# A change to a kernel

A Trainium2 kernel in raw Bass. Each change is traced through the code before it is run; then its result is given, and at the end why.

## The inputs

From the reference program:

~~~python
D_MODEL = 1024
BATCH = 1
SEQ = 256
DEPTH = 1
D_MIX = D_MODEL
HEAD_DIM = 64
D_RWKV = D_MIX // 2
D_NSA = D_MIX - D_RWKV
RWKV_HEADS = D_RWKV // HEAD_DIM
NSA_Q_HEADS = D_NSA // HEAD_DIM
NSA_KV_HEADS = 2
NSA_GROUP = NSA_Q_HEADS // NSA_KV_HEADS
D_KV = NSA_KV_HEADS * HEAD_DIM
LORA_W = 64
LORA_A = 64
LORA_G = 128
RWKV_SIZES = (D_RWKV, D_RWKV, D_RWKV, LORA_W, LORA_A, LORA_G)
N_RWKV_COLS = sum(RWKV_SIZES)
CMP_BLOCK = 32
CMP_STRIDE = 16
CMP_HIDDEN = 256
SEL_BLOCK = 64
SEL_TOPK = 16
WINDOW = 512
Q_BLOCK = 128
NSA_SIZES = (D_NSA, D_KV, D_KV, D_KV, D_KV, D_KV, D_KV, 3 * NSA_Q_HEADS)
N_NSA_COLS = sum(NSA_SIZES)
N_IN = N_RWKV_COLS + N_NSA_COLS
D_FF = -(-8 * D_MODEL // (3 * 256)) * 256
NORM_EPS = 1e-6
GN_EPS = 64e-5
NEG = -1e30
BIG = 1e30
DEPTH_2 = 2
EPS = 1e-6
BLOCK_Q = 128
D_FF_2 = 2816
GLA_HEADS = 4
GLA_DK = 64
GLA_DV = 128
GLA_GATE_RANK = 16
GLA_GATE_NORMALIZER = 16.0
GLA_CHUNK = 64
FOX_HEADS = 8
FOX_DH = 64
DSA_HEADS = 16
DSA_DH = 64
def setup_inputs(seed=0):
    out = dict(first_inputs(seed))
    for name, value in second_inputs(seed + 1).items():
        if name != "x":
            out[name + "_2"] = value
    return out
def setup_inputs(seed=0):
    import zlib
    import numpy as np
    out = dict(_drawn_inputs(seed))
    spreads = {}
    factors = {'rwkv_k_k': 2.725,
     'rwkv_lnx_w': 2.933,
     'rwkv_lnx_b': 4.095,
     'nsa_pe_k': 5.528,
     'gla_b_gate_2': 5.475,
     'gla_norm_g_2': 3.893,
     'mla_kv_norm_g_2': 8.0,
     'final_norm_g_2': 2.73}
    for name, (base, spread) in spreads.items():
        noise = np.random.default_rng([zlib.crc32(name.encode()), seed]).standard_normal(out[name].shape)
        drawn = base * np.exp(spread * noise) if base else spread * noise
        out[name] = __import__('jax').numpy.asarray(drawn.astype(out[name].dtype))
    for name, factor in factors.items():
        out[name] = (out[name] * factor).astype(out[name].dtype)
    return out
~~~

## The kernel

This version passes the check below. Parts that the changes do not touch are left out, as marked.

~~~python
from contextlib import ExitStack
import numpy as np
import concourse.bass as bass
from concourse import mybir
F32 = mybir.dt.float32
F32R = mybir.dt.float32r
U8 = mybir.dt.uint8
ALU = mybir.AluOpType
ACT = mybir.ActivationFunctionType
AX = mybir.AxisListType
P = 128
T, D = 256, 1024
# ... lines 13 to 15 left out
HD = 64
# ... lines 17 to 19 left out
LEVELS = 7
# ... lines 21 to 24 left out
         ("ffn2", FC), ("ffn3", FC), ("odd_in", 5), ("uk_uv", 2), ("odd_out", 3), ("ffn4", FC)]
BASE = {}
NSLOTS = 0
for _name, _n in SLOTS:
# ... lines 29 to 35 stand in the diff
          ("pe_k", 16), ("pe_v", 16), ("t5", 16), ("t5_onehot", 384), ("alibi", 256), ("alibi_cmp", 2 * 16),
          ("any_ok", 2), ("causal", 256), ("causal_r", 256)]
COL = {}
NCONST = 0
# ... lines 40 to 42 left out
MASKS = 512 + 2 * LEVELS * P
IN_ITEMS = ([("col", 0), ("col", 1)] + [("col", b) for b in range(2, 6)] + [("zw", j) for j in range(4)]
            + [("za", j) for j in range(4)] + [("g", j) for j in range(4)] + [("col", b) for b in range(6, 22)]
            + [("tok", 0), ("tok", 1), ("gate", 0)])
EVEN_ITEMS = ([("small", 0)] + [("col", b) for b in range(4)] + [("gz", 0), ("gz", 1)]
              + [("tok", t, n) for n in range(3) for t in range(TT)] + [("col", b) for b in range(12, 24)])
GLA_AFTER = {("col", 12): 0, ("col", 13): 1, ("col", 14): 2}
# ... lines 50 to 61 left out
def build(nc, x_in, wstream, gains, consts_in, masks_in, scratch, out):
    ctx = ExitStack()
    with ctx:
        at = {}
# ... lines 66 to 68 left out
        def over(name, shape, under, skip=0):
            return nc.alloc_sbuf_tensor_at(name, shape, F32R, offset=at[under] + 4 * skip)
        names = ("x0_loaded x1_loaded first_loaded consts_loaded masks_loaded masks_ready gain0 gain1 land0 land1 "
# ... lines 72 to 78 stand in the diff
                 "gates_ready gates_ps gate_tok S_ps max_ready p_ready pT_ps npT_ev pT_ev0 pT_ev1 o_ps o_ready oT_ps gk_ab gk_cs "
                 "gla_k go_ready f_ps gla_ready c_ss c_rs c_n c_ps c_ev w_ps w_ev dbias_ready idx_ps idx_relu idx_acc sel_ready t5_ps t5_sb t5_out "
                 "t5_in stored").split()
# ... lines 82 to 92 left out
        msk = sb("msk", [P, MASKS], U8)
        small = sb("small", [P, 256])
        WK = 20480
        wk = sb("wk", [P, WK])
        ps = [ctx.enter_context(nc.psum_tensor(f"ps{i}", [P, 512], F32)) for i in range(8)]
        def C(name, lo=0, hi=None):
            o, n = COL[name]
            return cst[:, o + lo:o + (n if hi is None else hi)]
        def W(off, *shape):
            n = int(np.prod(shape))
            a = wk[:, off:off + n]
            if len(shape) == 2:
                a = a.rearrange("p (a b) -> p a b", b=shape[1])
            if len(shape) == 3:
                a = a.rearrange("p (a b c) -> p a b c", b=shape[1], c=shape[2])
            return a
# ... lines 109 to 132 left out
        pr, pk, pv = W(0, 4, T), W(1024, 4, T), W(2048, 4, T)
        gg, kk, kp = W(3072, 4, T), W(4096, 4, T), W(1024, 4, T)
        sgm, agm = xn[:, 0, :].rearrange("p (a b) -> p a b", b=T), xn[:, 1, :].rearrange("p (a b) -> p a b", b=T)
        ytok = W(5120, TT, 512)
        tmp = W(5120, 4, T)
# ... lines 138 to 143 left out
        raw = W(14336, 4, 257)
        Pb = W(16384, 2, 512)
        csp = W(16384, 4, T)
        lora = W(17408, 2, T)
# ... lines 148 to 153 left out
        A_PAIRS = {("tok", 0): 0, ("tok", 1): 1, ("gate", 0): 2}
        A_COMPRESS = {1: 3, 7: 4, 13: 5, 19: 6, 25: 7}
        bktok = yT[:, 4:8, :].rearrange("p (w c) n -> p w (c n)", w=2)
# ... lines 157 to 162 stand in the diff
        hid = sb("hid", [P, 2, 2, 48])
        kcT = sb("kcT", [P, 2, 16])
        vc = sb("vc", [16, 2, HD])
# ... lines 166 to 180 left out
        def att_units(kind):
            units = []
            for t in range(TT):
                K, tk = P * (t + 1), slice(t * P, (t + 1) * P)
                if kind == "nsa":
                    for b in range(3):
                        for h in range(8):
                            g, slope = h // 4, 2.0 ** -(h + 1)
                            u = dict(q=qT[:, h % 4, tk], scale=slope)
# ... lines 190 to 197 left out
                if kind == "fox":
                    for h in range(8):
                        units.insert(2 * h + t, dict(
                            q=fqT[:, h // 2, tk], k=fkT[h // 4][:, h // 2 % 2, h % 2, 0:K], K=K, scale=1.0,
                            v=[evtok[:, kt, 512 + h * HD:512 + (h + 1) * HD] for kt in range(t + 1)],
                            dist=fbias[t][:, h, :]))
                if kind == "dsa":
                    for h in range(16):
                        units.append(dict(q=oqT[:, h // 2, tk], k=khT[h % 2][:, h // 2, 0:K], K=K, scale=1.0,
# ... lines 207 to 248 left out
        for n, it in enumerate(EVEN_ITEMS):
            if it[0] == "col":
# ... lines 251 to 253 left out
        for n, it in enumerate(ODD_ITEMS):
# ... lines 255 to 266 left out
        for k, items in (("in", IN_ITEMS), ("even", EVEN_ITEMS), ("odd", ODD_ITEMS)):
            for n in range(len(items)):
                late = n - {"in": len(items), "even": EVEN_ITEMS.index(("col", 12)), "odd": ODD_ITEMS.index(("q", 4))}[k]
# ... lines 270 to 272 left out
        def fox_steps(it):
            if it[0] == "col" and it[1] >= FOX_FROM:
# ... lines 275 to 277 left out
        PIECES = [[(0, 1, 3, 0), (1, 1, 6, 5), None], [("heads", 4, 7, 7), ("heads", 6, 8, 7), None],
# ... lines 279 to 298 left out
        def _(sp):
            for t in range(TT):
                sp.dma_start(x[:, t, :], x_in[t * P:(t + 1) * P, :]).then_inc(s[f"x{t}_loaded"], 16)
            for i in range(RING):
# ... lines 303 to 309 stand in the diff
                    sp.wait_ge(s[f"free{j}"], r + 1)
                    sp.dma_start(ring[:, j, :],
                                 wstream[bass.ds(r * RING + (RING + j), 1)].rearrange("a p n -> p (a n)")
                                 ).then_inc(s[f"land{j}"], 16)
            for i in range(RING * (rounds + 1), NSLOTS):
                sp.wait_ge(s[f"free{i % RING}"], i // RING)
                sp.dma_start(ring[:, i % RING, :], wstream[i]).then_inc(s[f"land{i % RING}"], 16)
            for t in range(TT):
                for half in range(2):
                    sp.wait_ge(s[("out0_ready", "out1_ready")[t]], half + 1)
                    sp.dma_start(out[t * P:(t + 1) * P, half * 512:(half + 1) * 512],
                                 x[:, t, half * 512:(half + 1) * 512]).then_inc(s["stored"], 16)
            sp.wait_ge(s["stored"], 16 * 2 * TT)
# ... lines 323 to 325 left out
        def _(pe):
            def land(i):
                pe.wait_ge(s[f"land{i % RING}"], 16 * (i // RING + 1))
            def mm(o, l, r, start=True, stop=True):
                return pe.matmul(o, l, r, start=start, stop=stop, skip_group_check=True)
# ... lines 331 to 438 left out
            def piece(o, j):
# ... lines 440 to 442 left out
                if o == 1:
                    if j == 0:
                        pe.wait_ge(s["item_ev"], IB["even"] + EVEN_ITEMS.index(("col", 11 + 1)))
# ... lines 446 to 452 left out
                if o == 2:
                    pe.wait_ge(s["item_ev"], IB["odd"] + len(ODD_ITEMS))
# ... lines 455 to 511 left out
            def item(q):
                if BANK_BEFORE[q]:
                    pe.wait_ge(s["item_ev"], BANK_BEFORE[q])
# ... lines 515 to 540 left out
            def freed(n, i):
                pe.wait_ge(s["item_ps"], n)
                pe.sem_inc(s[f"free{i % RING}"], 1)
            def w_in():
                b = BASE["w_in"]
                for n, it in enumerate(IN_ITEMS):
                    q = IB["in"] + n
                    bank = item(q)
                    if it[0] == "col":
                        last = col_split("in", bank, it[1], None if n else 0)
                    elif it[0] in ("zw", "za", "g"):
                        if it == ("zw", 0):
                            pe.wait_ge(s["consts_loaded"], 16)
                            pe.wait_ge(s["lora_in"], 3)
# ... lines 555 to 561 left out
                            for m, (a, p) in enumerate(PASSES):
                                last = mm(bank[0:24, 0:T], w_gate[a][:, 24 * k:24 * k + 24], uT_r[p][:, k, :],
                                          k == 0 and m == 0, k == KC - 1 and m == 2)
                    last.then_inc(s["item_ps"], 1)
# ... lines 566 to 575 stand in the diff
                            last = mm(ps[2 + c // 2][:, (c % 2) * T:(c % 2 + 1) * T], C("pair_ones"), tmp[:, c, :])
                        last.then_inc(s["bon_ps"], 1)
                    if it == ("col", 16):
                        pe.wait_ge(s["shift_ready"], 14)
                        for t in range(TT):
                            rwkv_tok(ps[t], pv, t)
# ... lines 582 to 587 left out
            def rwkv_A(p):
                t, c, k = p // 4, p % 4, p // 2
                tk = slice(t * P, (t + 1) * P)
# ... lines 591 to 596 left out
                rows_ = [slice(HD * h, HD * (h + 1)) for h in range(2)]
# ... lines 598 to 606 left out
            def rwkv():
# ... lines 608 to 729 left out
            def gla_T(t):
                pe.wait_ge(s["yn_ready"], 2 + t + 1)
                pe.wait_ge(s["item_ev"], IB["even"] + len(EVEN_ITEMS) - 2 + t)
# ... lines 733 to 735 left out
            def compress():
                b = BASE["cmp_w1"]
                pe.wait_ge(s["cmp_z"], 2)
                pe.wait_ge(s["item_ev"], IB["in"] + len(IN_ITEMS))
# ... lines 740 to 776 left out
            def fox(i):
                units, b = UN["fox"], UB["fox"]
                n = len(units)
                if i < n:
                    u, a = b + i, units[i]
                    pe.wait_ge(s["item_ev"], IB["even"] + EVEN_ITEMS.index(("col", 13 + 2 * (i // 4))) + 1)
# ... lines 783 to 805 left out
            def dsa(i):
                units, b = UN["dsa"], UB["dsa"]
                n = len(units)
                if i < n:
                    u, a = b + i, units[i]
                    if i < 16:
                        pe.wait_ge(s["item_ev"], IB["odd"] + ODD_ITEMS.index(("kh", i // 2)) + 1)
# ... lines 813 to 833 left out
            def even_in():
                b = BASE["even_in"]
                for n, it in enumerate(EVEN_ITEMS):
# ... lines 837 to 844 left out
                    elif it[0] == "gz":
                        if it[1] == 0:
                            pe.wait_ge(s["item_ev"], IB["even"] + 1)
# ... lines 848 to 854 left out
                    last.then_inc(s["item_ps"], 1)
# ... lines 856 to 887 left out
            def gla(stage):
# ... lines 889 to 894 left out
                if stage == 1:
                    pe.wait_ge(s["item_ev"], IB["even"] + EVEN_ITEMS.index(("col", 12)))
# ... lines 897 to 905 left out
            def odd_in():
                b = BASE["odd_in"]
                b_ukv = BASE["uk_uv"]
                def idx(m):
# ... lines 910 to 912 left out
                    if m == 0:
                        pe.wait_ge(s["item_ev"], IB["odd"] + ODD_ITEMS.index(("qi", 3)) + 1)
                    mm(ps[m % 2][:, 0:P * (t + 1)], qiT[:, h // 2, t * P:(t + 1) * P],
                       kiT[:, h % 2, 0:P * (t + 1)]).then_inc(s["idx_ps"], 1)
                for n, it in enumerate(ODD_ITEMS):
# ... lines 918 to 954 left out
                    last.then_inc(s["item_ps"], 1)
# ... lines 956 to 961 left out
                    if it == ("qi", 0):
                        pe.wait_ge(s["item_ev"], IB["odd"] + ODD_ITEMS.index(("small", 0)) + 1)
# ... lines 964 to 1002 left out
        def _(act):
            cnt = {}
            def A(ins, name="a_step", n=1):
                cnt[name] = cnt.get(name, 0) + n
                ins.then_inc(s[name], n)
                act.wait_ge(s[name], cnt[name])
# ... lines 1009 to 1019 left out
            def split_hi(n, t):
                for c in range(KC):
                    if c % 4 == 0 or t and c % 2 == 0:
                        act.wait_ge(s["xT_ps"], 6 * TN[n] + (2 + c // 2 if t else c // 4) + 1)
                    act.mul(uT_r[0][:, c, t * P:(t + 1) * P], xT_at(n, t, c), gain_c(n, c)).then_inc(s["uT_hi"], 1)
# ... lines 1025 to 1066 left out
            def ffn(f, norm):
# ... lines 1068 to 1095 left out
                with act.Fori(0, 4 * LOOPS, 4) as r:
                    for j in range(4):
                        step(2 + j, r, r * 4)
                for c in range(2 + 4 * LOOPS, FC):
                    step(c)
            def w_in():
                for n, it in enumerate(IN_ITEMS):
                    q = IB["in"] + n
                    act.wait_ge(s["item_ps"], q + 1)
                    bank = ps[ITEM_BANK[q]][:, 0:T]
                    name, j = it
# ... lines 1107 to 1113 stand in the diff
                        if j == 1:
                            act.wait_ge(s["shift_ready"], 2)
                            A(act.activation(td[0:64, :], lora[0:64, 0, :], ACT.Tanh), "lora_in")
                            A(act.copy(td[64:128, :], lora[64:128, 0, :]), "lora_in")
# ... lines 1118 to 1125 stand in the diff
                        A(act.mul(qT[:, j - 14, :], bank, C("q_scale", j - 14, j - 13)), "item_ev")
                    elif name == "col" and j in (18, 19):
                        z = (zk, zv)[j - 18]
                        for g in range(2):
                            for par in range(2):
                                ins = act.copy(z[par * HD:(par + 1) * HD, g, :], bank[g * HD:(g + 1) * HD, par:T:2])
                                A(ins, "item_ev" if (g, par) == (1, 1) else "a_step")
                        act.copy(z[:, 2, 0:16], C(("pe_k", "pe_v")[j - 18])).then_inc(s["cmp_z"], 1)
                    elif name == "col" and j in (20, 21):
                        for g in range(2):
                            r = slice(g * HD, (g + 1) * HD)
                            A(act.copy((ksT, kwT)[j - 20][r, g, :], bank[r, :]), "item_ev" if g else "a_step")
                    elif name == "tok":
                        A(act.copy(vsw[:, j, :], bank), "item_ev")
                    else:
# ... lines 1141 to 1147 stand in the diff
                            act.wait_ge(s["tok_ps"], t + 1)
                            A(act.copy(vtok[t], ps[t][:, :]), "tok_ev")
                    if name == "col" and 14 <= j < 18:
# ... lines 1151 to 1156 left out
            def decays(c):
                for t in range(TT):
                    tk = slice(t * P, (t + 1) * P)
                    i = 2 * c + t
                    for o, src, sc, b0 in ((E1, cs, -DECAY, 32), (E2, cs, DECAY, 40), (E3, csp, -DECAY, 32)):
                        act.activation(o[:, c, tk], src[:, c, tk], ACT.Exp, scale=sc,
                                       bias=small[:, b0 + i:b0 + i + 1]).then_inc(s["e_ready"], 1)
                if c == 3:
                    act.activation(small[:, 48:52], small[:, 52:56], ACT.Exp, scale=-DECAY).then_inc(s["e_ready"], 1)
            def rwkv():
# ... lines 1167 to 1205 left out
            def nsa(i):
                units = UN["nsa"]
                n = len(units)
                if 1 <= i < n + 1:
# ... lines 1210 to 1215 left out
                    act.activation(nPp[:, u % 3, 0:a["K"]], nSS[:, u % 3, 0:a["K"]], ACT.Exp, scale=-1.0,
                                   bias=nmax[:, u % 4:u % 4 + 1],
# ... lines 1218 to 1279 left out
            def fox(i):
                units, b = UN["fox"], UB["fox"]
                n = len(units)
                if 1 <= i < n + 1:
# ... lines 1284 to 1287 left out
                    act.activation(fPp[:, u % 3, 0:a["K"]], fSS[:, u % 3, 0:a["K"]], ACT.Exp, scale=-1.0,
                                   bias=nmax[:, u % 4:u % 4 + 1],
# ... lines 1290 to 1296 left out
            def dsa(i):
                units, b = UN["dsa"], UB["dsa"]
                n = len(units)
                if 1 <= i < n + 1:
# ... lines 1301 to 1306 left out
                    act.activation(fPp[:, u % 3, 0:a["K"]], fSS[:, u % 3, 0:a["K"]], ACT.Exp, scale=-1.0,
                                   bias=nmax[:, u % 4:u % 4 + 1],
# ... lines 1309 to 1315 left out
            def even_in():
                for n, it in enumerate(EVEN_ITEMS):
# ... lines 1318 to 1321 left out
                    act.wait_ge(s["item_ps"], q + 1)
# ... lines 1323 to 1372 left out
            def gla_decays():
                act.wait_ge(s["gk_cs"], 1)
                for c in range(2):
                    for t in range(TT):
                        tk = slice(t * P, (t + 1) * P)
                        i = 2 * c + t
                        act.activation(gE1[:, c, tk], gcs[:, c, tk], ACT.Exp, scale=1 / 16.0,
                                       bias=small[:, 64 + i:65 + i]).then_inc(s["e_ready"], 1)
                        act.activation(gE2[:, c, tk], gcs[:, c, tk], ACT.Exp, scale=-1 / 16.0,
                                       bias=small[:, 72 + i:73 + i]).then_inc(s["e_ready"], 1)
                act.activation(small[:, 80:82], small[:, 84:86], ACT.Exp, scale=1 / 16.0).then_inc(s["e_ready"], 1)
# ... lines 1384 to 1390 left out
            def odd_in():
                for n, it in enumerate(ODD_ITEMS):
# ... lines 1393 to 1406 left out
                    act.wait_ge(s["item_ps"], q + 1)
# ... lines 1408 to 1455 left out
            rwkv()
# ... lines 1457 to 1476 left out
            for half in range(2):
                hs = slice(half * 512, (half + 1) * 512)
                act.wait_ge(s["rstd_ready"], 2 * 9 + 2)
                act.wait_ge(s["xg_ready"], half + 1)
                act.mul(x[:, 1, hs], xn[:, 1, hs], rstd(9)[:, 1:2]).then_inc(s["out1_ready"], 1)
        @block.gpsimd
        def _(gp):
            cnt = {}
            def G(ins, name="g_step"):
                cnt[name] = cnt.get(name, 0) + 1
                ins.then_inc(s[name], 1)
                gp.wait_ge(s[name], cnt[name])
            def rsqrt(o, i, scale, eps, name):
                n = i.shape[1]
                G(gp.tensor_scalar(o, i, scale, eps, ALU.mult, ALU.add))
                G(gp.tensor_tensor(o, o, C("neg_half", 0, n), ALU.pow), name)
            def norm(n):
                o = rstd(n)
                gp.wait_ge(s["ss_ready"], SQ0[n] + 1)
                rsqrt(o[:, 0:1], ss[0], 1.0, 1e-6, "rstd_ready")
                gp.wait_ge(s["ss_ready"], SQ0[n] + 2)
                if SQ_PARTS[n] == 2:
                    rsqrt(o[:, 1:2], ss[1], 1.0, 1e-6, "rstd_ready")
                else:
                    G(gp.tensor_scalar(small[:, 9:10], ss[1], 1.0, 1e-6, ALU.mult, ALU.add))
                    gp.wait_ge(s["ss_ready"], SQ0[n] + 3)
                    G(gp.tensor_tensor(o[:, 1:2], ss[2], small[:, 9:10], ALU.add))
                    G(gp.tensor_tensor(o[:, 1:2], o[:, 1:2], C("neg_half", 0, 1), ALU.pow), "rstd_ready")
            G(gp.memset(raw[:, :, 0:1], 0.0), "scan_in")
            G(gp.memset(zk[:, 2, :], 0.0), "scan_in")
            G(gp.memset(zv[:, 2, :], 0.0), "scan_in")
            gp.wait_ge(s["first_loaded"], 16)
            norm(0)
            gp.wait_ge(s["masks_loaded"], 16)
            G(gp.tensor_copy(msk[:], W(10240, MASKS)), "masks_ready")
            for k in (ksT, kwT, kcT[:]):
                G(gp.memset(k, 0.0), "pads_ready")
            G(gp.memset(Sst, 0.0))
            gp.wait_ge(s["shift_ready"], 14)
            eye = ident.unsqueeze(1).to_broadcast([P, 4, P])
            for k in range(QUADS):
                G(gp.tensor_copy(Mm[:, 4 * k:4 * k + 4, :], eye), "eye_ready")
            gp.wait_ge(s["ab_ready"], 1)
            for k in range(QUADS):
                G(gp.tensor_copy(Mt[:, 4 * k:4 * k + 4, :], eye), "eye_ready")
                if k == 3:
                    gp.wait_ge(s["item_ps"], IB["in"] + len(IN_ITEMS))
                G(gp.memset(AA4[k], 0.0), "id_ready")
            for t in range(TT):
                gp.wait_ge(s["var_ready"], t + 1)
# ... lines 1527 to 1531 left out
            for k in fkT:
                G(gp.memset(k, 0.0), "pads_ready")
            G(gp.memset(gA, 0.0), "id_ready")
            G(gp.memset(gS, 0.0), "id_ready")
            for t in range(TT):
                gp.wait_ge(s["var_ready"], 2 + t + 1)
# ... lines 1538 to 1541 left out
            G(gp.memset(kiT, 0.0), "pads_ready")
            G(gp.memset(khT[0], 0.0), "pads_ready")
            gp.wait_ge(s["xT_ps"], 6 * TN[7] + 6)
            G(gp.memset(khT[1], 0.0), "pads_ready")
            gp.wait_ge(s["c_ss"], 2)
            rsqrt(small[:, 90:92], small[:, 88:90], 1.0 / 256, 1e-6, "c_rs")
            gp.wait_ge(s["t5_in"], 16)
            for i, a in enumerate(UN["dsa"]):
                u, K = UB["dsa"] + i, a["K"]
                gp.wait_ge(s["sel_ready"], i // 16 + 1)
                if i >= 4:
                    gp.wait_ge(s["max_ready"], u - 3)
                G(gp.tensor_tensor(dbias[:, i % 4, 0:K], a["t5"], a["sel"], ALU.add), "dbias_ready")
# ... lines 1555 to 1557 left out
        def _(v):
            cnt = {}
            def V(ins, name="v_step"):
                cnt[name] = cnt.get(name, 0) + 1
                ins.then_inc(s[name], 1)
                v.wait_ge(s[name], cnt[name])
# ... lines 1564 to 1602 left out
            def lo_block(kind, blk):
                i = (BASE[kind_slot(kind)] + blk // 3) % RING
                v.wait_ge(s["hi_blk"], PB[kind] + blk + 1)
                f = blk % 3 * P
                view = lambda r: r[:, i, :].rearrange("p (k f) -> p k f", k=KC)[:, :, f:f + P]
                v.tensor_tensor(view(ring_r), view(ring), w_h[kind][blk // 3 % 2][:, :, f:f + P].bitcast(F32),
                                ALU.subtract).then_inc(s["lo_blk"], 1)
            def lo_a(f, c, r=0):
                q, i = FC * f, BASE[f"ffn{f}"] + c
                v.wait_ge(s["hi_a"], r + (q + c + 1))
                v.tensor_tensor(w_gu[:, c % 2, 1, :], slot(i)[:, 0:2 * D], w_gu[:, c % 2, 0, :].bitcast(F32),
                                ALU.subtract).then_inc(s["lo_a"], 1)
            def lo_b(f, c, r=0):
                q, i = FC * f, BASE[f"ffn{f}"] + c
                v.wait_ge(s["hi_b"], r + (q + c + 1))
                v.tensor_tensor(w_dn[:, c % 2, 1, :], slot(i)[:, 2 * D:3 * D], w_dn[:, c % 2, 0, :].bitcast(F32),
                                ALU.subtract).then_inc(s["lo_b"], 1)
                v.wait_ge(s["lo_b"], r + (q + c + 1))
                v.sem_inc(s[f"free{i % RING}"], 1)
            def residual(scale, n, last, value):
                for i, (t, half) in enumerate(PARTS):
# ... lines 1624 to 1628 left out
                    V(v.scalar_tensor_tensor(xs, ps[2 * t + half][:, :], scale, xs, ALU.mult, ALU.add), "x_done")
            def ffn(f, scale):
                q = FC * f
                def step(c, r=0):
# ... lines 1633 to 1646 left out
                    v.tensor_tensor(hr[:, 1, :], h, hr[:, 0, :].bitcast(F32), ALU.subtract).then_inc(s["h_ready"], 1)
# ... lines 1648 to 1651 left out
                    elif f == 1 and c == FC - 2:
                        lo_block("even", 0)
                        v.wait_ge(s["small_hi"], 1)
                        v.tensor_tensor(w_small[1][:, :], C("even_small"), w_small[0][:, :].bitcast(F32),
                                        ALU.subtract).then_inc(s["small_lo"], 1)
                    elif f == 3 and c == FC - 1:
                        lo_block("odd", 0)
                        v.wait_ge(s["small_hi"], 2)
                        v.tensor_tensor(w_osmall[1][:, :], C("odd_small"), w_osmall[0][:, :].bitcast(F32),
                                        ALU.subtract).then_inc(s["small_lo"], 1)
# ... lines 1662 to 1670 left out
                for c in range(2 + 4 * LOOPS, FC):
                    step(c)
                residual(scale, NORM_AFTER_FFN[f], "down_done", q + FC)
# ... lines 1674 to 1685 stand in the diff
                            v.wait_ge(s["gate_hi"], 1)
                            v.tensor_tensor(w_gate[1][:, :], C("gate_w"), w_gate[0][:, :].bitcast(F32),
                                            ALU.subtract).then_inc(s["gate_lo"], 1)
                lo_block("in", 1)
                lo_block("in", 2)
# ... lines 1691 to 1718 stand in the diff
                    V(v.scalar_tensor_tensor(tmp[:, c, :], pr[:, c, :], C("r_k", c, c + 1), kp[:, c, :],
                                             ALU.mult, ALU.mult), "rk_ready" if c == 3 else "v_step")
                shift([10])
                lo_block("in", 14)
                shift([11])
                lo_block("in", 15)
                for c in range(4):
                    for t in range(TT):
                        tk = slice(t * P, (t + 1) * P)
                        V(v.tensor_tensor_scan(cs[:, c, tk], C("ones"), sgm[:, c, tk], 0.0, ALU.mult, ALU.add))
                V(v.tensor_tensor(csp, cs, sgm, ALU.subtract))
# ... lines 1730 to 1732 left out
                V(v.tensor_tensor(small[:, 52:56], cs[:, :, 127], cs[:, :, 63], ALU.subtract))
                V(v.tensor_tensor(small[:, 52:56], small[:, 52:56], cs[:, :, 191], ALU.add), "csm_ready")
                for j in range(12, 14):
                    shift([j])
                    lo_block("in", j + 4)
                lo_block("in", 18)
                v.wait_ge(s["bon_ps"], 1)
                v.wait_ge(s["tok_ps"], 2)
                for c in range(2):
                    V(v.tensor_tensor(pv[:, 2 * c:2 * c + 2, :], ps[2 + c][:, :].rearrange("p (a b) -> p a b", a=2),
                                      pv[:, 2 * c:2 * c + 2, :], ALU.mult), "bonus_read" if c else "v_step")
                lo_block("in", 19)
                arv = arT.rearrange("p c t (w n) -> p c t w n", w=2)
                for c in range(4):
                    v.wait_ge(s["e_ready"], 6 * c + 6)
                    re = lambda a: a[:, c, :].rearrange("p (t n) -> p t n", t=2)
                    V(v.scalar_tensor_tensor(arv[:, c, :, 0, :], re(kk), -1.0, re(E3), ALU.mult, ALU.mult))
                    V(v.tensor_tensor(arv[:, c, :, 1, :], re(pr), re(E1), ALU.mult))
                    if c % 2:
                        lo_block("in", 20 + c // 2)
                V(v.tensor_tensor(bT, kk, agm, ALU.mult))
                V(v.tensor_tensor(bT, bT, E2, ALU.mult))
                lo_block("in", 22)
                v.wait_ge(s["e_ready"], 25)
                V(v.tensor_tensor(kT_, kp, E2, ALU.mult), "ab_ready")
                lo_block("in", 23)
            def rwkv():
                for u in range(RWKV_UNITS):
# ... lines 1761 to 1767 left out
                    if u % 4 == 3:
                        v.wait_ge(s["Mm_ps"], 4 * (k + 1))
                        for par in range(2):
                            V(v.copy_predicated(Mm[:, 4 * k + par:4 * k + 4:2, :],
                                                mask(0).unsqueeze(1).to_broadcast([P, 2, P]),
                                                ps[2 + par][:, 0:256].rearrange("p (u n) -> p u n", u=2)),
                              "M_ready" if par else "v_step")
# ... lines 1775 to 1830 left out
            def nsa_result(g):
# ... lines 1832 to 1836 left out
                dst = onsa[:, t, :].rearrange("p (h n) -> p h n", h=8)
# ... lines 1838 to 1872 left out
                    V(v.tensor_scalar(yT[:, c, tk], ps[(2, 7)[t]][:, c * P:(c + 1) * P], C("lnx_w", c, c + 1),
                                      C("lnx_b", c, c + 1), ALU.mult, ALU.add), "ynT_ev" if c == 3 else "v_step")
# ... lines 1875 to 1920 left out
            def piece(o, j):
                v.wait_ge(s["y_hi"], Y0[o] + j + 1)
                if PIECES[o][j] is None:
                    ins = v.tensor_tensor(uT_r[1][:, 0:4, :], yT[:, 0:4, :], uT_r[0][:, 0:4, :].bitcast(F32),
                                          ALU.subtract)
                else:
# ... lines 1927 to 1930 left out
                    ins = v.tensor_tensor(uT_r[1][at_], ps[bank][:, :].rearrange("p (c n) -> p c n", c=n),
                                          uT_r[0][at_].bitcast(F32), ALU.subtract)
                ins.then_inc(s["y_lo"], 1)
            def w_lo(o, b, c):
                v.wait_ge(s["wo_hi"], KC * o + c + 1)
                i, f = (b + c // 3) % RING, c % 3 * D
                v.tensor_tensor(ring_r[:, i, f:f + D], ring[:, i, f:f + D], wo_h[o][:, f:f + D].bitcast(F32),
                                ALU.subtract).then_inc(s["wo_lo"], 1)
# ... lines 1939 to 1955 left out
            def even_in():
                for blk in range(1, 10):
                    lo_block("even", blk)
                v.wait_ge(s["item_ev"], IB["even"] + EVEN_ITEMS.index(("gz", 1)) + 1)
# ... lines 1960 to 2143 left out
    return list(np.concatenate([g, u, down.reshape(FC, P, D)], axis=2))
# ... lines 2145 to 2148 left out
def columns(vec):
    return np.ascontiguousarray(vec.reshape(-1, P).T)
def lay_out(i):
# ... lines 2152 to 2154 left out
    rwkv = np.concatenate([r(1536, 1792), r(512, 1024), r(0, 512), r(1024, 1536)])
    q = np.concatenate([q0 + h * HD + r(HD) for j in range(4) for h in (j, j + 4)])
    kv = q0 + 512
    in_cols = np.concatenate([rwkv, q, kv + r(256), kv + 256 + r(128), kv + 512 + r(128), kv + 384 + r(128),
                              kv + 640 + r(128)])
    slots = column_blocks(w_in, in_cols)
    pieces = np.concatenate([i["nsa_cmp_k_w1"][0], i["nsa_cmp_v_w1"][0]]).reshape(32, P, 256)
    for a in range(0, 32, 12):
        slots.append(padded(pieces[a:a + 12].transpose(1, 0, 2).reshape(P, -1)))
    slots += row_blocks(np.concatenate([i["w_out"][0][512:], i["w_out"][0][:512]]))
# ... lines 2165 to 2169 left out
    e_cols = np.concatenate([r(0, 512), 512 + r(512), 2576 + r(512)]
                            + [a + P * j + r(P) for j in range(4) for a in (1552, 2064)] + [1024 + r(512)])
    slots += column_blocks(ev, e_cols)
    slots += row_blocks(np.concatenate([i["even_w_out_2"][0][512:], i["even_w_out_2"][0][:512]]))
    slots += ffn2(0, 1) + ffn2(1, 0)
    o_cols = np.concatenate([1792 + r(64), 1792 + r(64), 1024 + r(256), 1280 + r(512), r(1024)])
# ... lines 2176 to 2185 left out
    gain_c = np.concatenate([columns(g) for g in gains], axis=1)
    gains = np.concatenate([gains[2], gains[9]])
# ... lines 2188 to 2190 left out
    z64 = np.zeros((64, 512), np.float32)
    ck2 = i["nsa_cmp_k_w2"][0].reshape(2, P, HD).transpose(1, 0, 2)
    cv2 = i["nsa_cmp_v_w2"][0].reshape(2, P, HD).transpose(1, 0, 2).reshape(P, P)
    p_, c_ = np.arange(P)[:, None], np.arange(T)[None, :]
    dist = P + p_ - c_
    causal = np.where(dist >= 0, 0.0, NEG)
    end = np.arange(16)[None, :] * CMP_STRIDE + 31
    cmp_d = np.concatenate([np.where(end <= t * P + p_, -np.abs(t * P + p_ - end).astype(np.float64), NEG)
                            for t in range(TT)], axis=1)
    d = np.maximum(255 - np.arange(384), 0)
    large = 16 + (np.log(np.maximum(d, 1) / 16) / np.log(8.0) * 16 + 1e-9).astype(np.int64)
    bucket = np.where(d < 16, d, np.minimum(large, 31))
    c = {
        "ident": np.eye(P), "gain_c": gain_c, "reverse": np.eye(P)[::-1], "pair_ones": np.kron(np.eye(2), np.ones((HD, HD))), "ones": np.ones((P, P)),
        "w2": np.concatenate([i["rwkv_w2"][0], z64]), "a2": np.concatenate([z64, i["rwkv_a2"][0]]),
        "g2": i["rwkv_g2"][0], "gate_w": small_w(w_in, q0 + 1280 + r(24)),
        "even_small": small_w(np.concatenate([ev, np.zeros((D, 1), ev.dtype)], axis=1),
                              np.concatenate([1536 + r(16), np.full(16, -1), 3088 + r(8)])), "odd_small": small_w(od, 1856 + r(8)),
        "gla_gate": rows(i["gla_w_gate_2"][0]), "ck2": np.concatenate([ck2, ck2], axis=2).reshape(P, 256), "cv2": cv2,
        "pe_k": i["nsa_pe_k"][0].reshape(16, P).T, "pe_v": i["nsa_pe_v"][0].reshape(16, P).T,
        "t5": rows(i["t5_table_2"]), "t5_onehot": rows((bucket[None, :] == np.arange(32)[:, None]).astype(np.float32)),
        "alibi": np.where(dist >= 0, -dist, NEG), "alibi_cmp": cmp_d,
# ... lines 2213 to 2218 stand in the diff
        "q_scale": HD ** -0.5 * 2.0 ** (1 + np.arange(4)[None, :] + 4 * (p_ // HD)),
        "kv_norm": columns(i["mla_kv_norm_g_2"][0]),
    }
    for name, n in CONSTS:
        assert c[name].shape == (P, n), (name, c[name].shape)
# ... lines 2224 to 2230 stand in the diff
    import concourse.bacc as bacc
    from concourse.bass_utils import run_bass_kernel_spmd
    arrays = lay_out({k: np.asarray(v) for k, v in inputs.items()})
# ... lines 2234 to 2240 left out
~~~

## The check

Each version is built for the chip and then run in the instruction-level simulator with its race detector on. The run must end, and the outputs must be finite and agree with the reference within bounds. A version can fail by a data race, a semaphore race, a deadlock, NaN or inf, wrong values, a read of memory that it has not written, or a refusal by the build. The simulator fills memory that was never written with NaN and refuses most reads of bytes that still belong to an earlier tile.

## Change 1, to the kernel above

~~~diff
--- before.py
+++ after.py
@@ -29,7 +29,7 @@
     BASE[_name] = NSLOTS
     NSLOTS += _n
 CONSTS = [("ident", P), ("neg_half", 2 * 16), ("gain_c", 10 * KC),
-          ("mu", 14), ("w0", 4), ("a0", 4), ("k_k", 4), ("k_a", 4), ("r_k", 4), ("lnx_w", 4), ("lnx_b", 4),
+          ("mu", 14), ("mu_rest", 14), ("w0", 4), ("a0", 4), ("k_k", 4), ("k_a", 4), ("k_a_rest", 4), ("r_k", 4), ("lnx_w", 4), ("lnx_b", 4),
           ("gla_b", 2), ("gla_norm", 1), ("fox_b", 1), ("kv_norm", 2), ("q_scale", 4),
           ("reverse", P), ("pair_ones", P), ("ones", P), ("w2", 512), ("a2", 512), ("g2", 512), ("gate_w", KC * 24),
           ("even_small", KC * 40), ("odd_small", KC * 8), ("gla_gate", 256), ("ck2", 256), ("cv2", 128),
@@ -72,7 +72,7 @@
                  "land2 land3 free0 free1 free2 free3 a_step v_step g_step ss_ready rstd_ready diag_ready x_done "
                  "g23_ready xg_ready x2_done out0_ready out1_ready xT_ps acc_done bc_ps bc_ready gu_gate gu_ps gs_ready us_ready silu_ready h_mul h_hi h_ready down_done hi_a hi_b lo_a lo_b hi_blk lo_blk "
                  "small_hi small_lo gate_hi gate_lo uT_hi uT_lo rwkv_ready y_hi y_lo wo_hi wo_lo op_chunk "
-                 "item_ps item_ev shift_ready lora_in raw_free kk_sq n2_ps kk_clamped kk_sqrt rk_ready bon_ps "
+                 "item_ps item_ev shift_ready lora_in raw_in raw_free kk_sq a_scaled n2_ps kk_clamped kk_sqrt kk_inv inv_ps rk_ready bon_ps "
                  "bonus_read pads_ready eye_ready csm_ready e_ready scan_in ab_ready tok_ps tok_ev id_ready A_ps Mm_ps "
                  "A_read P_ps P_ev dM_ps M_ready MT_ps Mt_ready rhs_ps rhs_ev sa_ps sa_ev y_ps s_ps y_ev s_ev var_ready "
                  "grs_ready yn_ready ynT_ps ynT_ev cmp_z cmp_h cmp_row cmp_hT cmp_hact cmp_kv cmp_ready "
@@ -157,6 +157,9 @@
         Sst = ffb[:, 0:2, :].rearrange("p a (c n) -> p (a c) n", c=2)
         RH, SA = ffb[:, 2:4, :].rearrange("p a n -> p (a n)"), Pb[:, 0, :]
         glT = ffb[:, 3, :]
+        shifted = [lora[:, 0, :], lora[:, 1, :]] + [m[:, j, :] for m in (pk, pr, pv) for j in range(4)]
+        a_scale = W(8192, 4, T)
+        spread_heads = W(10240 + MASKS, P)
         misc = sb("misc", [P, 1280])
         zk, zv = (misc[:, 384 * i:384 * (i + 1)].rearrange("p (a n) -> p a n", a=3) for i in range(2))
         vsw = misc[:, 768:1280].rearrange("p (t n) -> p t n", t=TT)
@@ -303,7 +306,7 @@
                 sp.dma_start(ring[:, i, :], wstream[i]).then_inc(s[f"land{i}"], 16)
                 if i == 1:
                     sp.dma_start(cst[:, FIRST:NCONST], consts_in[:, FIRST:NCONST]).then_inc(s["consts_loaded"], 16)
-            sp.dma_start(W(10240, MASKS), masks_in).then_inc(s["masks_loaded"], 16)
+            sp.dma_start(W(10240, MASKS + P), masks_in).then_inc(s["masks_loaded"], 16)
             rounds = (NSLOTS - RING) // RING
             with sp.Fori(0, rounds) as r:
                 for j in range(RING):
@@ -566,10 +569,17 @@
                     if (it[0] == "col" and it[1] % 3 == 2) or it == ("tok", 1):
                         freed(q + 1, b + 7 if it[0] == "tok" else b + it[1] // 3)
                     if it == ("g", 3):
-                        pe.wait_ge(s["kk_sq"], 1)
+                        pe.wait_ge(s["kk_sq"], 4)
                         for c in range(4):
-                            last = mm(ps[c // 2][:, (c % 2) * T:(c % 2 + 1) * T], C("pair_ones"), tmp[:, c, :])
+                            last = mm(ps[0][32 * c:32 * c + 32, 0:T], C("pair_ones")[:, 0:P:4], tmp[:, c, :])
                         last.then_inc(s["n2_ps"], 1)
+                    if it == ("col", 8):
+                        pe.wait_ge(s["kk_inv"], 1)
+                        pe.wait_ge(s["masks_loaded"], 16)
+                        for c in range(4):
+                            r = slice(32 * c, 32 * c + 32)
+                            last = mm(ps[c // 2][:, (c % 2) * T:(c % 2 + 1) * T], spread_heads[r, :], tmp[r, 0, :])
+                        last.then_inc(s["inv_ps"], 1)
                     if it == ("col", 14):
                         pe.wait_ge(s["rk_ready"], 1)
                         for c in range(4):
@@ -1107,7 +1117,8 @@
                     if name == "col" and j < 14:
                         if j >= 4:
                             act.wait_ge(s["raw_free"], j - 3)
-                        A(act.copy(raw[:, j % 4, 1:257], bank), "item_ev")
+                        act.copy(raw[:, j % 4, 1:257], bank).then_inc(s["raw_in"], 1)
+                        A(act.mul(shifted[j], bank, C("mu_rest", j, j + 1)), "item_ev")
                         if j == 5:
                             act.wait_ge(s["consts_loaded"], 16)
                             act.copy(w_gate[0][:, :], C("gate_w")).then_inc(s["gate_hi"], 1)
@@ -1118,8 +1129,15 @@
                             A(act.activation(tg, lora[:, 1, :], ACT.Sigmoid), "lora_in")
                     elif name == "zw":
                         A(act.activation(sgm[:, j, :], bank, ACT.Sigmoid, bias=C("w0", j, j + 1)), "item_ev")
+                        if j == 3:
+                            act.wait_ge(s["shift_ready"], 6)
+                            for c in range(4):
+                                act.activation(tmp[:, c, :], pk[:, c, :], ACT.Square, scale=C("k_k", c, c + 1)
+                                               ).then_inc(s["kk_sq"], 1)
                     elif name == "za":
                         A(act.activation(agm[:, j, :], bank, ACT.Sigmoid, bias=C("a0", j, j + 1)), "item_ev")
+                        act.activation(a_scale[:, j, :], agm[:, j, :], ACT.Identity, scale=C("k_a", j, j + 1),
+                                       bias=C("k_a_rest", j, j + 1)).then_inc(s["a_scaled"], 1)
                     elif name == "g":
                         A(act.copy(gg[:, j, :], bank), "item_ev")
                     elif name == "col" and j < 18:
@@ -1141,7 +1159,7 @@
                         A(act.copy(glT[0:24, :], bank[0:24, :]), "item_ev")
                     if it == ("col", 7):
                         act.wait_ge(s["kk_clamped"], 1)
-                        A(act.activation(tmp, tmp, ACT.Sqrt), "kk_sqrt")
+                        A(act.activation(tmp[:, 0, :], tmp[:, 0, :], ACT.Sqrt), "kk_sqrt")
                     hi_after("in", n)
                     if it == ("col", 17):
                         for t in range(TT):
@@ -1674,12 +1692,11 @@
             def w_in():
                 v.wait_ge(s["scan_in"], 3)
                 order = {j: n for n, it in enumerate(IN_ITEMS) if it[0] == "col" for j in [it[1]]}
-                dst = [lora[:, 0, :], lora[:, 1, :]] + [m[:, j, :] for m in (pk, pr, pv) for j in range(4)]
                 def shift(js):
                     for j in js:
+                        v.wait_ge(s["raw_in"], j + 1)
                         v.wait_ge(s["item_ev"], IB["in"] + order[j] + 1)
-                        V(v.tensor_tensor(dst[j], raw[:, j % 4, 0:256], raw[:, j % 4, 1:257], ALU.subtract))
-                        V(v.scalar_tensor_tensor(dst[j], dst[j], C("mu", j, j + 1), raw[:, j % 4, 1:257],
+                        V(v.scalar_tensor_tensor(shifted[j], raw[:, j % 4, 0:256], C("mu", j, j + 1), shifted[j],
                                                  ALU.mult, ALU.add), "shift_ready")
                         v.sem_inc(s["raw_free"], 1)
                         if j == 10:
@@ -1691,28 +1708,23 @@
                 for j in range(6):
                     shift([j])
                     lo_block("in", j + 3)
-                for c in range(4):
-                    V(v.tensor_scalar(kk[:, c, :], pk[:, c, :], C("k_k", c, c + 1), None, ALU.mult))
-                V(v.tensor_tensor(tmp, kk, kk, ALU.mult), "kk_sq")
                 lo_block("in", 9)
                 v.wait_ge(s["n2_ps"], 1)
-                for c in range(2):
-                    V(v.tensor_scalar(tmp[:, 2 * c:2 * c + 2, :], ps[c][:, :].rearrange("p (a b) -> p a b", a=2),
-                                      1e-24, None, ALU.max), "kk_clamped" if c else "v_step")
+                V(v.tensor_scalar(tmp[:, 0, :], ps[0][:, 0:T], 1e-24, None, ALU.max), "kk_clamped")
                 shift([6])
                 lo_block("in", 10)
                 shift([7])
+                lo_block("in", 11)
                 v.wait_ge(s["kk_sqrt"], 1)
-                for c in range(4):
-                    V(v.reciprocal(tmp[:, c, :], tmp[:, c, :]))
-                    if c == 1:
-                        lo_block("in", 11)
-                V(v.tensor_tensor(kk, kk, tmp, ALU.mult))
+                V(v.reciprocal(tmp[:, 0, :], tmp[:, 0, :]), "kk_inv")
                 shift([8])
                 lo_block("in", 12)
+                v.wait_ge(s["inv_ps"], 1)
                 for c in range(4):
-                    V(v.tensor_scalar(tmp[:, c, :], agm[:, c, :], -1.0, C("k_a", c, c + 1), ALU.add, ALU.mult))
-                V(v.scalar_tensor_tensor(kp, tmp, 1.0, pk, ALU.add, ALU.mult))
+                    V(v.scalar_tensor_tensor(kk[:, c, :], pk[:, c, :], C("k_k", c, c + 1),
+                                             ps[c // 2][:, (c % 2) * T:(c % 2 + 1) * T], ALU.mult, ALU.mult))
+                v.wait_ge(s["a_scaled"], 4)
+                V(v.tensor_tensor(kp, a_scale, pk, ALU.mult))
                 shift([9])
                 lo_block("in", 13)
                 for c in range(4):
@@ -2213,6 +2225,7 @@
         "any_ok": np.concatenate([(p_ + t * P >= 31).astype(np.float32) for t in range(TT)], axis=1),
         "causal": causal, "causal_r": causal[::-1], "neg_half": np.full((P, 32), -0.5),
         "mu": columns(i["mu_shift"][0][rwkv]), "w0": columns(i["rwkv_w0"][0]), "a0": columns(i["rwkv_a0"][0]),
+        "mu_rest": 1.0 - columns(i["mu_shift"][0][rwkv]), "k_a_rest": 1.0 - columns(i["rwkv_k_a"][0]),
         "k_k": columns(i["rwkv_k_k"][0]), "k_a": columns(i["rwkv_k_a"][0]), "r_k": columns(i["rwkv_r_k"][0].reshape(-1)),
         "lnx_w": columns(i["rwkv_lnx_w"][0]), "lnx_b": columns(i["rwkv_lnx_b"][0]), "gla_b": columns(i["gla_b_gate_2"][0]),
         "gla_norm": columns(i["gla_norm_g_2"][0]), "fox_b": rows(i["fox_b_f_2"][0][:, None]),
@@ -2224,7 +2237,8 @@
     consts = np.concatenate([c[name].astype(np.float32) for name, _ in CONSTS], axis=1)
     strict, incl = (p_ < p_.T), (p_ <= p_.T)
     below = [((p_ // b) % 2 == 1) & (p_.T // b == p_ // b - 1) for b in (1 << lv for lv in range(LEVELS))]
-    masks = np.concatenate([strict, incl, strict, incl] + below + [m.T for m in below], axis=1).astype(np.float32)
+    heads = np.where(p_ % 32 // 16 == p_.T // HD, 1 / 16, 0.0)
+    masks = np.concatenate([strict, incl, strict, incl] + below + [m.T for m in below] + [heads], axis=1).astype(np.float32)
     return {"x_in": np.ascontiguousarray(i["x"][0]), "wstream": wstream, "gains": gains, "consts_in": consts,
             "masks_in": masks}
 def kernel(**inputs):
~~~

### Trace

1. The diff, hunk by hunk.
- CONSTS gains `mu_rest` (14) and `k_a_rest` (4).
- Semaphores `raw_in`, `a_scaled`, `kk_inv` and `inv_ps` are added.
- Views `shifted`, `a_scale` = W(8192, 4, T) and `spread_heads` = W(12544, 128) are added.
- The mask DMA grows by P columns.
- PE at `("g", 3)` writes four 32-row outputs in `ps[0]`. At `("col", 8)` it adds four K=32 matmuls into `ps[0]` and `ps[1]`.
- ACT writes `raw` and `shifted[j]`, squares into `tmp`, writes `a_scale`, and takes the square root of `tmp[:, 0, :]` only.
- VectorE's shift becomes one instruction. The norm, `kk` and `kp` code is rewritten, and `lo_block("in", 11)` moves.
- Host: `mu_rest`, `k_a_rest` and `heads`.

2. Constants. `rwkv` holds 256+512+512+512 = 1792 indices, so `columns` gives [128, 14] and `mu_rest` matches its declared width; `k_a_rest` is [128, 4]. ACT now reads `mu_rest` at item 0, while its printed `act.wait_ge(s["consts_loaded"], 16)` stands at j == 5. Is it loaded? The DMA under that semaphore covers `cst[:, FIRST:NCONST]`, and FIRST is in left-out lines. VectorE reads the neighbouring `mu` from shift 0 with no such wait printed in its `w_in`. The small columns stand ahead of `reverse`, which suggests that they are under `first_loaded`, but that line is not shown. This stays open, with no printed fault.

3. Masks. `heads` is [128, 128], so the concatenation is 2304+128 = 2432 columns, equal to `MASKS + P`. The view runs from 12544 to 12672, below `raw` at 14336. PE waits `masks_loaded` 16 before reading it. GpSimd copies only MASKS columns. Could later tensors overwrite either new view? `cs`, `csp`, the exponentials and `arT` come after VectorE has passed `inv_ps` and read `a_scale`. The exact offsets of `cs`, the exponentials and `arT` and the places of `td` and `tg` are left out.

4. Shift arithmetic. ACT writes cur·(1−mu) into `shifted[j]`; VectorE computes prev·mu plus that, in place with the same pattern. This equals (prev−cur)·mu+cur. VectorE waits `raw_in` j+1 for the copy and `item_ev` for the mul. For j=0 these are 1 and item 0; for j=6, 7 and n=18; for j=13, 14 and its item. The raw slot for j=4 is guarded by `raw_free` 1.

5. The bank after two ACT readers: `item_ev` now rides on the mul, and the copy before it also reads the bank. Can PE overwrite the bank before the copy has read it? The Trainium skill's TensorE page calls ACT strict FIFO, and the copy has the same [128, 256] shape ahead of the mul, which reads the same bank. The mul's completion therefore follows the copy's reads.

6. Squares. At `zw` 3 ACT waits `shift_ready` 6. Does this close a cycle? VectorE needs shifts 0..5 and, between them, `lo_block` 3..7. Columns 0..5 are all evicted by ACT before `zw` (items 0..5). High blocks 3..7 must come from `hi_after` at n ≤ 8; that schedule is left out. Buffer reuse permits it: block 6 needs column 3 finished, block 7 column 4. Nothing printed needs `zw` 3 before shift 5. The four increments give `kk_sq` 4, which PE awaits at `g` 3.

7. The narrow norm. `C("pair_ones")[:, 0:P:4]` is [128, 32]: sixteen columns of the first head, sixteen of the second. Output rows 32c..32c+15 hold head 2c, the next sixteen head 2c+1. Starts 0, 32, 64 and 96 are legal column tiles. All four use start in `ps[0]`, but in different quadrants, and no group accumulates. VectorE clamps all 128 rows after `n2_ps`; every row is written. ACT takes the square root after `kk_clamped`, and VectorE the reciprocal after `kk_sqrt`.

8. Deadlock around column 8. VectorE goes clamp, shift 6, `lo_block` 10, shift 7, `lo_block` 11, `kk_sqrt`, reciprocal. ACT at column 7 needs only `kk_clamped`, already given, then proceeds to `hi_after` and column 8. PE issues column 8, its `item_ps` and its `freed` before waiting `kk_inv`. High block 11 reuses the place last used by block 8, and PE issues column 8 before it waits `kk_inv`. Block 12 reuses block 9's place, and PE issues column 9 only after the `kk_inv` wait, but VectorE gives `kk_inv` before `lo_block` 12. Shift 8 needs column 8's eviction, which precedes nothing PE withholds. After that VectorE waits `inv_ps`, which PE can give. No cycle appears.

9. Spreading back. `spread_heads[r, :]` holds 1/16 where `p % 32 // 16` equals the column's head; sixteen identical rows sum to the inverse. Each output is [128, 256], half of `ps[0]` or `ps[1]`. The clamp's read of `ps[0]` precedes, through `kk_inv`. The next printed users of these banks, `rwkv_tok` at column 16, wait `shift_ready` 14, after VectorE's read. ITEM_BANK is left out.

10. Row tiles. c=0 uses rows 0..31 and c=1 rows 32..63, and both write `ps[0]` across all four quadrants, with no wait between. The skill's PSUM page says that different row tiles may not access one bank at the same time, and that software must order them. This is a real hazard for silicon at columns 0..255 against 256..511. The two write disjoint bytes on one engine, and the TensorE page has matmuls complete in program order. Each group is one matmul with start, so cleared bits lose nothing and the values are right. Whether the detector treats two PE writes as a bank conflict is not shown; this is the main risk.

11. Remaining operands. `kk` takes `pk` from SBUF and one PSUM input, which is legal. Its value is pk·k_k·inverse. `kk` is complete before `kp` overwrites `pk`, since V waits each time. `a_scale` is a·k_a + (1−k_a), so `kp` matches the old 1+(a−1)·k_a; `a_scaled` reaches 4 after the `za` items. ACT reads `agm` after A has waited. PE has finished reading `tmp` (`inv_ps`) before VectorE rewrites it for `r_k`. Identity and Square with pointer scales are plain ACTIVATE forms.

12. Weighing. Arithmetic, counts and wait order agree on every printed line. The riskiest new access is the pair of row-tiled matmuls in one bank at column 8. In-order completion on PE, disjoint columns and the `inv_ps` wait close it for values, but the bank rule leaves a possible B. The unseen FIRST and the unseen W offsets are smaller doubts. The forecast is a pass with that reservation.

Verdict before the run: it passes the check (chance of passing: 62 in 100).

### Result

The version failed with a data race.

~~~text
PsumBankConflict: PSUM bank conflict (core 0): PE WRITE(ps0) and the earlier PE WRITE(ps0) both use PSUM bank 0, partitions 0-31, and nothing orders them: the earlier instruction is PE instruction #249 and engine PE is only synchronized with PE instructions through #248. PSUM collision: two Tensor Engine matmuls from different row tiles (stationary operands at SBUF partitions 0 and 32, tiling mode 32x128) write the same PSUM bank quadrant (partitions 0-127 and 0-127) without ordering. The PE array runs different row tiles of one tiling mode concurrently; on trn2 this is NRT error 1004 (PSUM_COLLISION) at 4 or more fp32 columns per matmul and silently wrong sums at 1-2 columns.
Prior Instruction I-440 :  PE Matmult wait:S[masks_loaded]>=16 out=[dt.float32@ps0_set:[[512, 128], [1, 256]]] in=[dt.float32@wk_set+5120:[[20480, 32], [1, 256]], dt.float32@wk_set+12544:[[20480, 32], [1, 128]]] start_tensor_calc=True stop_tensor_calc=True tile_size=(32, 128) tile_position=(0, 0) 
Current Instruction I-441 :  PE Matmult out=[dt.float32@ps0_set+256:[[512, 128], [1, 256]]] in=[dt.float32@wk_set+660480:[[20480, 32], [1, 256]], dt.float32@wk_set+667904:[[20480, 32], [1, 128]]] start_tensor_calc=True stop_tensor_calc=True tile_size=(32, 128) tile_position=(32, 0) 
~~~

## Trying a fix

Step 10 found this fault: I-440 (c=0, tile position (0, 0)) and I-441 (c=1, position (32, 0)) both write `ps0`. PE is synchronized only through #248, while #249 is the earlier write. The c=2 and c=3 pair repeats the slip in `ps[1]`.

~~~diff
--- before.py
+++ after.py
@@ -579,6 +579,8 @@
                         for c in range(4):
                             r = slice(32 * c, 32 * c + 32)
-                            last = mm(ps[c // 2][:, (c % 2) * T:(c % 2 + 1) * T], spread_heads[r, :], tmp[r, 0, :])
-                        last.then_inc(s["inv_ps"], 1)
+                            if c:
+                                pe.wait_ge(s["inv_ps"], c)
+                            mm(ps[c // 2][:, (c % 2) * T:(c % 2 + 1) * T], spread_heads[r, :], tmp[r, 0, :]
+                               ).then_inc(s["inv_ps"], 1)
                     if it == ("col", 14):
                         pe.wait_ge(s["rk_ready"], 1)
@@ -1720,5 +1722,5 @@
                 shift([8])
                 lo_block("in", 12)
-                v.wait_ge(s["inv_ps"], 1)
+                v.wait_ge(s["inv_ps"], 4)
                 for c in range(4):
                     V(v.scalar_tensor_tensor(kk[:, c, :], pk[:, c, :], C("k_k", c, c + 1),
~~~

Each spreading matmul now increments `inv_ps` on completion, and the next one waits for that count, so no two row tiles overlap in `ps[0]` or `ps[1]`. VectorE waits for all 4 increments. PE waits only on matmuls already issued, so no cycle arises. The remaining risk is a hidden fault after column 8, such as a left-out offset that overlaps `a_scale`, or a bank from ITEM_BANK; most of the new code before it has already run. Chance of passing: 86 in 100.

The patched version passed the check.

The pass confirms that ordering the four spreading matmuls by `inv_ps` clears the conflict, with the rest of the change kept; the patched version was not run on a chip. The patch cures the fault but orders more than needed: the wait before c=2 separates writes to `ps[0]` and `ps[1]`, which need no order for this rule. It gives up any overlap among the four row tiles. The printed lines show no other place to mend.

## Why change 1 failed

The deciding rule is in the Trainium skill's PSUM page: different row tiles of one tiling mode may not write one bank × quadrant without ordering, and software has to supply that order. Before the change, the two matmuls per bank took `C("pair_ones")` and `tmp[:, c, :]` over all 128 partitions, so they shared one row tile. A chip is harmed too: the page measured error 1004 at 4 or more fp32 columns, and these matmuls write 256.

The trace in hindsight. Step 10 had the pair and the rule, but discounted them with "The two write disjoint bytes on one engine, and the TensorE page has matmuls complete in program order."

Neither reason answers the rule. A collision is counted by bank × quadrant, not by address, so columns 0..255 against 256..511 are no defence. Completion in order is not execution one at a time: the same TensorE page has matmuls in different row groups starting about 4 ns apart and overlapping.

The step also concluded that "the values are right" and left open whether the detector covers two PE writes. The PSUM page measured that very pairing as an error. The printed `r`, `c // 2` and `T` = 256 were enough to decide it.

Step 12 then ranked a breach of a stated rule as a doubt. Step 9 set the writes against other users of the banks, not against one another. The `inv_ps` wait that step 12 leaned on holds back VectorE; it puts nothing between two matmuls.

To carry over. When matmuls of one tiling mode take their operands from different row tiles, as with starts at partitions 0, 32, 64 and 96 here, check that no two of these row tiles write the same PSUM bank and quadrant without ordering. Disjoint columns and in-order completion on TensorE do not make it safe.
